# Transformer block: pooling and convolution mixer, cross-attention, top-4 mixture of experts

A Trainium2 kernel in raw Bass, and a series of changes to it. Each change is traced through the code, then its result is given.

The kernel runs one block on 256 tokens: a pooling and gated convolution mixer, cross-attention to `mem`, a mixture of 32 experts with four per token, and a final normalisation. Each engine has its own instruction stream, and counted semaphores order them; the large weights stream through the 16 slots of `ring`, released by `chunks_used`. For the experts, `place` holds a token's 1-based rank within each expert, or 0 where the expert was not picked. `select` compares it with `slot_no` to build the one-hot `sel`, by which the Tensor engine gathers tokens into 64 slots, and `selg`, which carries the gates for the scatter back into `h_rows`. A first pass visits every expert once, and `more_rounds` reopens, with a shift, those whose count exceeds what the earlier passes served.

## The inputs

The reference program's inputs, by name, type and shape:

~~~text
x: float32 [1, 256, 1024]
mem: float32 [1, 256, 1024]
g_mix: float32 [1, 1024]
w_in: float32 [1, 1024, 2048]
w_pool: float32 [1, 4, 128, 128]
pool_scale: float32 [1, 512]
conv_w: float32 [1, 3, 512]
w_out: float32 [1, 1024, 1024]
g_xattn: float32 [1, 1024]
g_mem: float32 [1, 1024]
w_q: float32 [1, 1024, 1024]
w_k: float32 [1, 1024, 1024]
w_v: float32 [1, 1024, 1024]
w_o: float32 [1, 1024, 1024]
g_moe: float32 [1, 1024]
w_router: float32 [1, 1024, 32]
b_router: float32 [1, 32]
w_gate_up: float32 [1, 32, 1024, 2048]
b_gate_up: float32 [1, 32, 2048]
w_down: float32 [1, 32, 1024, 1024]
b_down: float32 [1, 32, 1024]
g_final: float32 [1024]
~~~

## The kernel

This version passes the check below. Parts that the changes do not touch are left out, as marked.

~~~python
from contextlib import ExitStack
import numpy as np
import concourse.bass as bass
from concourse import mybir
F32 = mybir.dt.float32
I32 = mybir.dt.int32
ALU = mybir.AluOpType
ACT = mybir.ActivationFunctionType
AX = mybir.AxisListType
P = 128
D = 1024
KC = D // P
SEQ = 256
TC = SEQ // P
HALF = 512
GROUPS = 4
WINDOWS = (2, 4, 8, 16)
PAD = max(WINDOWS)
CONV_K = 3
HEADS = 4
HEAD_DIM = D // HEADS
E = 32
TOP_K = 4
CAP = 64
LOAD = 32
ROUNDS = SEQ // LOAD
LIMIT = 7.0
ALPHA = 1.702
EPS = 1e-5
FAR = 1e30
RING = 16
CHUNK = 2048
UNROLL = 4
PER_EXPERT = 12
W_IN_ORDER = (0, 1, 4, 6, 2, 5, 7, 3)
FRONT = 8 + 5 * 4
ROW_MIX, ROW_XATTN, ROW_MEM, ROW_MOE, ROW_POOL, ROW_CONV, ROW_ROUTER = 0, 8, 16, 24, 32, 36, 48
N_ROWS = 49
A_USES = ["u0", "u1", "C0", "v0", "B0", "C1", "v1", "B1", "k0", "pool0", "k1", "pool1", "k2", "k3",
          "q0", "s0", "q1", "s1", "q2", "s2", "q3", "s3", "o0", "o1", "o2", "o3", "logits"]
T_USES = [["x0", "x2", "mem0", "mem2", "h0", "h2", "P0", "P2", "g0", "g2", "route"],
          ["vec", "x1", "x3", "mem1", "mem3", "h1", "h3", "P1", "P3", "g1", "g3"]]
def a_use(name):
    return A_USES.index(name)
def t_use(name):
    b = 0 if name in T_USES[0] else 1
    return b, T_USES[b].index(name) + 1
def program(nc, x, mem, g_mix, w_in, w_pool, pool_scale, conv_w, w_out, g_xattn, g_mem, w_q, w_k,
            w_v, w_o, g_moe, w_router, b_router, w_gate_up, b_gate_up, w_down, b_down, g_final, out):
    with ExitStack() as ctx:
        def sb(name, shape, dt=F32):
            return ctx.enter_context(nc.sbuf_tensor(name, shape, dt))
        def sem(name):
            return ctx.enter_context(nc.semaphore(name))
        ring = sb("ring", [P, RING, CHUNK])
        h_rows = sb("h_rows", [P, TC, D])
        n_rows = sb("n_rows", [P, TC, D])
        hnT = sb("hnT", [P, KC, SEQ])
        mem_rows = sb("mem_rows", [P, TC, D])
        mnT = sb("mnT", [P, KC, SEQ])
        kT = sb("kT", [P, KC, SEQ])
        v_rows = sb("v_rows", [P, TC, D])
        mixT = sb("mixT", [P, KC, SEQ])
        c_buf = sb("c_buf", [P, 2, SEQ])
        z_pad = sb("z_pad", [P, 2, 2 + SEQ])
        z_acc = sb("z_acc", [P, SEQ])
        ident = sb("ident", [P, P])
        tri = sb("tri", [P, P])
        ones = sb("ones", [P, P])
        slot_no = sb("slot_no", [P, CAP])
        count_r = sb("count_r", [P, PAD])
        vec_rows = sb("vec_rows", [N_ROWS, P])
# ... lines 73 to 86 left out
        place = sb("place", [P, TC, E + 1])
        cnt_i = sb("cnt_i", [1, E], I32)
        most_f = sb("most_f", [1, 1])
        most_i = sb("most_i", [1, 1], I32)
        def flat(t):
            return t[:].rearrange("p a b -> p (a b)")
        u_pad = flat(v_rows)[:, 0:GROUPS * (PAD + SEQ)].rearrange("p (g t) -> p g t", g=GROUPS)
        win = [flat(v_rows)[:, 1088 + 272 * i:1360 + 272 * i] for i in range(2)]
        early = flat(v_rows)[:, 1632:1632 + PAD]
        qT = mixT
        probs = flat(mem_rows).rearrange("p (c h m) -> p c h m", c=TC, h=HEADS)
        probsT = flat(mnT).rearrange("p (h c t) -> p h c t", h=HEADS, c=TC)
        oT = hnT
        xg_sb = flat(mem_rows)[:, 0:512]
        xT = [flat(mem_rows)[:, 512 * (1 + i):512 * (2 + i)] for i in range(2)]
        g_sb = flat(mem_rows)[:, 1536:1792]
        glu, lin, sig, act = (flat(mnT)[:, 512 * i:512 * (i + 1)] for i in range(4))
        bgu_sb = flat(kT)[0:E, :]
        actT = flat(v_rows)[:, 0:512]
        y_sb = flat(v_rows)[:, 512:1024]
        gfin = flat(v_rows)[:, 1024:2048]
        bdn_sb = flat(mixT)[0:E, 0:D]
        sel = flat(mixT)[:, 1024:1152].rearrange("p (c s) -> p c s", c=TC)
        selg = [flat(mixT)[:, 1152 + 256 * i:1408 + 256 * i].rearrange("p (c d s) -> p c d s", c=TC, d=2)
                for i in range(2)]
        onehot = [flat(mixT)[0:E, 1664 + 64 * i:1728 + 64 * i] for i in range(2)]
        ps = ctx.enter_context(nc.psum_tensor("ps", [P, 8, HALF], F32))
        bank_row = (2, 3, 4, 5)
        bank_t = (6, 7)
        bank_xg, bank_y = 2, 3
        slot_full = [sem(f"slot_full{i}") for i in range(RING)]
        x_in, mem_in, vec_in, wp_in, wr_in, bgu_in, bdn_in, gfin_in = (
            sem(n) for n in ("x_in", "mem_in", "vec_in", "wp_in", "wr_in", "bgu_in", "bdn_in", "gfin_in"))
        chunks_used = sem("chunks_used")
        cleared, consts = sem("cleared"), sem("consts")
        a_full, a_free = sem("a_full"), [sem("a_free0"), sem("a_free1")]
        t_full, t_free = [sem("t_full0"), sem("t_full1")], [sem("t_free0"), sem("t_free1")]
        row_full, row_free = sem("row_full"), sem("row_free")
        squares, root, scaled = sem("squares"), sem("root"), sem("scaled")
        var_ready = sem("var_ready")
        mixed = sem("mixed")
        pooled = sem("pooled")
        c_done, z_used = sem("c_done"), sem("z_used")
        h_added = sem("h_added")
        neg_max, exps, probs_ok = sem("neg_max"), sem("exps"), sem("probs_ok")
        log_rows, route_neg, route_exp, masked = sem("log_rows"), sem("route_neg"), sem("route_exp"), sem("masked")
        ranked, routed = sem("ranked"), sem("routed")
        link = sem("link")
        step_link = sem("step_link")
        onehot_ok, sel_ok, selg_ok = sem("onehot_ok"), sem("sel_ok"), sem("selg_ok")
        xg_full, xg_ok, xT_full, xT_ok = sem("xg_full"), sem("xg_ok"), sem("xT_full"), sem("xT_ok")
        gT_full, g_ok = sem("gT_full"), sem("g_ok")
        glu_ok, sig_ok, act_ok = sem("glu_ok"), sem("sig_ok"), sem("act_ok")
        aT_full, aT_ok, y_ok = sem("aT_full"), sem("aT_ok"), sem("y_ok")
        sc_full, sc_added = sem("sc_full"), sem("sc_added")
        end_ready, end_link, stored = sem("end_ready"), sem("end_link"), sem("stored")
        end_var, end_root, end_out = sem("end_var"), sem("end_root"), sem("end_out")
        block = ctx.enter_context(nc.Block())
        def columns(w, c):
            return w[0].rearrange("(k p) n -> p k n", p=P)[:, :, 256 * c:256 * (c + 1)]
        def rows(w, c):
            return w[0, 256 * c:256 * (c + 1), :].rearrange("(a p) n -> p a n", p=P)
        front = [("w_in", columns(w_in, b)) for b in W_IN_ORDER]
        front += [("w_k", columns(w_k, c)) for c in range(4)]
        front += [("w_out", rows(w_out, c)) for c in range(4)]
        front += [("w_v", rows(w_v, c)) for c in range(4)]
        front += [("w_q", columns(w_q, c)) for c in range(4)]
        front += [("w_o", rows(w_o, c)) for c in range(4)]
        first = {name: [n for n, _ in front].index(name) for name in ("w_in", "w_k", "w_out", "w_v", "w_q", "w_o")}
        assert len(front) == FRONT and UNROLL * PER_EXPERT % RING == 0
        def chunk(q):
            return ring[:, q % RING, :]
        def full(eng, q):
            eng.wait_ge(slot_full[q % RING], 16 * (q // RING + 1))
        others = [n for n in A_USES if n[0] not in "uCvBkq"]
        chunk_of = {n: first["w_in"] + i for i, n in enumerate(("u0", "u1", "C0", "v0", "B0", "C1", "v1", "B1"))}
        chunk_of.update({f"{m}{h}": first[f"w_{m}"] + h for m in "kq" for h in range(4)})
        def a_complete(eng, name):
            if name in chunk_of:
                eng.wait_ge(chunks_used, chunk_of[name] + 1)
            else:
                eng.wait_ge(a_full, others.index(name) + 1)
            return ps[:, a_use(name) % 2, :], a_free[a_use(name) % 2]
        def row_complete(eng, use, r):
            if r < 3:
                eng.wait_ge(row_full, 3 * ("w_out", "w_v", "w_o").index(use) + r + 1)
            else:
                eng.wait_ge(chunks_used, first[use] + 4)
        total = FRONT + E * PER_EXPERT
        def expert_source(e, c):
            if c < 8:
                return w_gate_up[0, bass.ds(e, 1), P * c:P * (c + 1), :].rearrange("o p n -> p (o n)")
            return w_down[0, bass.ds(e, 1), 256 * (c - 8):256 * (c - 7), :].rearrange("o (a p) n -> p (o a) n", p=P)
        def expert_target(slot, c):
            return ring[:, slot, :] if c < 8 else ring[:, slot, :].rearrange("p (a n) -> p a n", a=2)
        def more_rounds(eng, body):
            k_reg = eng.alloc_register(f"rounds_{eng.engine.name}")
            eng.reg_mov(k_reg, 0)
            eng.wait_ge(routed, 1)
            with eng.If(eng.value_load(most_i[0:1, 0:1], min_val=0, max_val=SEQ) > LOAD):
                for b in range(1, ROUNDS):
                    with eng.Fori(0, E) as e:
                        with eng.If(eng.value_load(cnt_i[0:1, bass.ds(e, 1)], min_val=0, max_val=SEQ) > LOAD * b):
                            k = eng.snap(k_reg, min_val=0, max_val=SEQ * TOP_K // LOAD)
                            body(b, e, k)
                            eng.reg_add(k_reg, k_reg, 1)
            return eng.snap(k_reg, min_val=0, max_val=SEQ * TOP_K // LOAD)
        @block.sync
        def _(sp):
            sp.dma_start(h_rows[:], x[0].rearrange("(c p) d -> p c d", p=P)).then_inc(x_in, 16)
            for q, (_, src) in enumerate(front):
                if q == 2:
                    sp.dma_start(mem_rows[:], mem[0].rearrange("(c p) d -> p c d", p=P)).then_inc(mem_in, 16)
                if q >= RING:
                    sp.wait_ge(chunks_used, q - RING + 1)
                dst = chunk(q).rearrange("p (k n) -> p k n", k=src.shape[1])
                sp.dma_start(dst, src).then_inc(slot_full[q % RING], 16)
            with sp.Fori(0, E // UNROLL) as turn:
                e0 = turn * UNROLL
                for i in range(UNROLL * PER_EXPERT):
                    sp.wait_ge(chunks_used, e0 * PER_EXPERT + (FRONT + i - RING + 1))
                    slot = (FRONT + i) % RING
                    sp.dma_start(expert_target(slot, i % PER_EXPERT),
                                 expert_source(e0 + i // PER_EXPERT, i % PER_EXPERT)).then_inc(slot_full[slot], 16)
            def load_again(b, e, k):
                sp.wait_ge(chunks_used, k * PER_EXPERT + total)
                for c in range(PER_EXPERT):
                    sp.dma_start(expert_target(c, c), expert_source(e, c)).then_inc(slot_full[c], 16)
            more_rounds(sp, load_again)
            for c in range(TC):
                sp.wait_ge(end_out, c + 1)
                sp.dma_start(out[0, P * c:P * (c + 1), :], n_rows[:, c, :]).then_inc(stored, 16)
            sp.wait_ge(stored, 16 * TC)
        @block.gpsimd
        def _(pool):
            pool.memset(vec_rows[:], 0.0).then_inc(cleared, 1)
            pool.memset(ident[:], 0.0).then_inc(cleared, 1)
            pool.memset(tri[:], 1.0).then_inc(cleared, 1)
            pool.wait_ge(cleared, 3)
            rows_of = [(ROW_MIX, g_mix[0].rearrange("(c p) -> c p", p=P)),
                       (ROW_XATTN, g_xattn[0].rearrange("(c p) -> c p", p=P)),
                       (ROW_MEM, g_mem[0].rearrange("(c p) -> c p", p=P)),
                       (ROW_MOE, g_moe[0].rearrange("(c p) -> c p", p=P)),
                       (ROW_POOL, pool_scale[0].rearrange("(c p) -> c p", p=P)),
                       (ROW_CONV, conv_w[0].rearrange("k (c p) -> (k c) p", p=P))]
            for r, src in rows_of:
                pool.dma_start(vec_rows[r:r + src.shape[0], :], src).then_inc(vec_in, 16)
            pool.dma_start(vec_rows[ROW_ROUTER:ROW_ROUTER + 1, 0:E], b_router).then_inc(vec_in, 16)
            pool.affine_select(out=ident[:], in_=ident[:], compare_op=ALU.not_equal, fill=1.0, base=0,
                               pattern=[[-1, P]], channel_multiplier=1).then_inc(consts, 1)
            pool.affine_select(out=tri[:], in_=tri[:], compare_op=ALU.is_gt, fill=0.0, base=0,
                               pattern=[[1, P]], channel_multiplier=-1).then_inc(consts, 1)
            pool.memset(ones[:], 1.0).then_inc(consts, 1)
            pool.memset(u_pad[:, :, 0:PAD], 0.0).then_inc(consts, 1)
            pool.memset(z_pad[:, :, 0:2], 0.0).then_inc(consts, 1)
            pool.iota(count_r[:], pattern=[[1, PAD]], base=1, channel_multiplier=0,
                      allow_small_or_imprecise_dtypes=True).then_inc(consts, 1)
            pool.iota(slot_no[:], pattern=[[1, CAP]], base=1, channel_multiplier=0,
                      allow_small_or_imprecise_dtypes=True).then_inc(consts, 1)
            pool.wait_ge(consts, 7)
            pool.memset(slot_no[:, LOAD:], -5000.0)
            pool.memset(gate[:, :, E:E + 1], 0.0).then_inc(consts, 1)
            pool.memset(place[:, :, E:E + 1], 0.0).then_inc(consts, 1)
            pool.memset(lg[:, :, E:E + 8], -FAR).then_inc(consts, 1)
            pool.memset(picks[:, :, TOP_K:8], -FAR).then_inc(consts, 1)
            pool.dma_start(wp_sb[:], w_pool[0].rearrange("g c d -> c g d")).then_inc(wp_in, 16)
            pool.dma_start(wr_sb[:], w_router[0].rearrange("(k p) e -> p k e", p=P)).then_inc(wr_in, 16)
            a_complete(pool, "s3")
            pool.dma_start(bgu_sb, b_gate_up[0]).then_inc(bgu_in, 16)
            pool.dma_start(bdn_sb, b_down[0]).then_inc(bdn_in, 16)
            a_complete(pool, "o3")
            pool.dma_start(gfin, g_final.partition_broadcast(P)).then_inc(gfin_in, 16)
        N_CONSTS = 11
        @block.tensor
        def _(pe):
            def t_begin(name):
                b, n = t_use(name)
                if n > 1:
                    pe.wait_ge(t_free[b], n - 1)
                return ps[:, bank_t[b], :], t_full[b]
            def transpose_rows(name, src, pair):
                bank, done = t_begin(f"{name}{pair}")
                for c in range(2):
                    for t in range(TC):
                        k = 2 * pair + c
                        mm = pe.transpose(bank[:, c * SEQ + t * P:c * SEQ + (t + 1) * P],
                                          src[:, t, k * P:(k + 1) * P], ident[:])
                mm.then_inc(done, 1)
            def a_begin(name):
                n = a_use(name)
                if n >= 2:
                    pe.wait_ge(a_free[n % 2], n // 2)
                return ps[:, n % 2, :]
            def project_columns(name, q, src):
                bank = a_begin(name)
                full(pe, q)
                w = chunk(q).rearrange("p (k n) -> p k n", k=KC)
                for f in range(2):
                    for k in range(KC):
                        mm = pe.matmul(bank[:, f * SEQ:(f + 1) * SEQ], w[:, k, f * P:(f + 1) * P], src[:, k, :],
                                       start=(k == 0), stop=(k == KC - 1), skip_group_check=True)
                mm.then_inc(chunks_used, 1)
            def project_rows(q0, c, srcT):
                full(pe, q0 + c)
                w = chunk(q0 + c).rearrange("p (a n) -> p a n", a=2)
                for r in range(4):
                    t, half = r // 2, r % 2
# ... lines 294 to 300 left out
                mm.then_inc(chunks_used, 1)
            pe.wait_ge(consts, 1)
            pe.wait_ge(vec_in, 16 * 7)
            bank, done = t_begin("vec")
# ... lines 305 to 317 left out
            def pool_product(i):
                bank = a_begin(f"pool{i}")
                pe.wait_ge(pooled, 2 * (i + 1))
                if i == 0:
                    pe.wait_ge(wp_in, 16)
                for g in range(2):
                    mm = pe.matmul(bank[:, g * SEQ:(g + 1) * SEQ], wp_sb[:, 2 * i + g, :], u_pad[:, 2 * i + g, PAD:],
                                   start=True, stop=True, skip_group_check=True)
                mm.then_inc(a_full, 1)
# ... lines 327 to 344 left out
            def query(h):
                project_columns(f"q{h}", first["w_q"] + h, hnT)
            def scores(h):
                bank = a_begin(f"s{h}")
                pe.wait_ge(a_free[a_use(f"q{h}") % 2], a_use(f"q{h}") // 2 + 1)
                if h == 0:
                    pe.wait_ge(a_free[a_use("k3") % 2], a_use("k3") // 2 + 1)
                    pe.wait_ge(a_free[a_use("k2") % 2], a_use("k2") // 2 + 1)
                for t in range(TC):
                    for a in range(2):
                        mm = pe.matmul(bank[:, t * SEQ:(t + 1) * SEQ], qT[:, 2 * h + a, t * P:(t + 1) * P],
                                       kT[:, 2 * h + a, :], start=(a == 0), stop=(a == 1), skip_group_check=True)
                mm.then_inc(a_full, 1)
            def turn_probs(h):
                bank, done = t_begin(f"P{h}")
                pe.wait_ge(probs_ok, h + 1)
                for m in range(TC):
                    for t in range(TC):
                        mm = pe.transpose(bank[:, m * SEQ + t * P:m * SEQ + (t + 1) * P],
                                          probs[:, t, h, m * P:(m + 1) * P], ident[:])
                mm.then_inc(done, 1)
# ... lines 366 to 377 left out
            def project_head(h):
                n = a_use(f"o{h}")
                pe.wait_ge(a_free[n % 2], n // 2 + 1)
                project_rows(first["w_o"], h, oT)
# ... lines 382 to 403 left out
            pe.wait_ge(masked, TC)
            pe.wait_ge(consts, N_CONSTS)
            bank = ps[:, 0, :]
            pe.matmul(bank[:, 0:E], tri[:], mask[:, 0, :], start=True, stop=True, skip_group_check=True)
# ... lines 408 to 412 left out
            def gather(s):
                pe.wait_ge(sel_ok, s + 1)
                for t in range(TC):
                    for half in range(2):
                        mm = pe.matmul(ps[CAP * half:CAP * (half + 1), bank_xg, :], sel[:, t, :],
                                       n_rows[:, t, half * HALF:(half + 1) * HALF], start=(t == 0), stop=(t == TC - 1),
                                       skip_group_check=True)
                mm.then_inc(xg_full, 1)
            def turn_tokens(s):
                pe.wait_ge(xg_ok, s + 1)
                for j in range(4):
                    mm = pe.transpose(ps[:, bank_t[0], j * P:(j + 1) * P], xg_sb[:, j * P:(j + 1) * P], ident[:])
                mm.then_inc(xT_full, 1)
            def gate_up(s, par, wait_chunk, ahead=1):
                pe.wait_ge(xT_ok, s + ahead)
                pe.wait_ge(onehot_ok, s + ahead)
                for bank in range(2):
                    for half in range(2):
                        pe.matmul(ps[CAP * half:CAP * (half + 1), bank, :], onehot[par],
                                  bgu_sb[:, bank * D + half * HALF:bank * D + (half + 1) * HALF], start=True, stop=False,
                                  skip_group_check=True)
                for k in range(KC):
                    w = wait_chunk(k)
                    lhsT = xT[par][:, (k % 4) * P + CAP * (k // 4):(k % 4) * P + CAP * (k // 4 + 1)]
                    for bank in range(2):
                        for half in range(2):
                            mm = pe.matmul(ps[CAP * half:CAP * (half + 1), bank, :], lhsT,
                                           w[:, bank * D + half * HALF:bank * D + (half + 1) * HALF], start=False,
                                           stop=(k == KC - 1), skip_group_check=True)
                    mm.then_inc(chunks_used, 1)
            def turn_gates(s, par, ahead=1):
                pe.wait_ge(selg_ok, s + ahead)
                for t in range(TC):
                    mm = pe.transpose(ps[:, bank_t[1], t * P:(t + 1) * P],
                                      selg[par][:, t, :, :].rearrange("p d s -> p (d s)"), ident[:])
                mm.then_inc(gT_full, 1)
            def turn_act(s):
                pe.wait_ge(act_ok, s + 1)
                pe.wait_ge(g_ok, s + 1)
                for j in range(4):
                    mm = pe.transpose(ps[:, bank_t[1], j * P:(j + 1) * P], act[:, j * P:(j + 1) * P], ident[:])
                mm.then_inc(aT_full, 1)
            def down(s, par, wait_chunk):
                for half in range(2):
                    pe.matmul(ps[CAP * half:CAP * (half + 1), bank_y, :], onehot[par],
                              bdn_sb[:, half * HALF:(half + 1) * HALF], start=True, stop=False, skip_group_check=True)
                pe.wait_ge(aT_ok, s + 1)
                for c in range(8, PER_EXPERT):
                    w = wait_chunk(c)
                    for a in range(2):
                        k = 2 * (c - 8) + a
                        lhsT = actT[:, (k % 4) * P + CAP * (k // 4):(k % 4) * P + CAP * (k // 4 + 1)]
                        for half in range(2):
                            mm = pe.matmul(ps[CAP * half:CAP * (half + 1), bank_y, :], lhsT,
                                           w[:, a * D + half * HALF:a * D + (half + 1) * HALF], start=False,
                                           stop=(k == KC - 1), skip_group_check=True)
                    mm.then_inc(chunks_used, 1)
            def scatter(s):
                pe.wait_ge(y_ok, s + 1)
                for t in range(TC):
                    for half in range(2):
                        rws = slice(CAP * half, CAP * (half + 1))
                        mm = pe.matmul(ps[:, (4 if t == 0 else 2) + half, :], g_sb[rws, t * P:(t + 1) * P],
                                       y_sb[rws, :], start=True, stop=True, skip_group_check=True)
                    mm.then_inc(sc_full, 1)
# ... lines 478 to 480 left out
            pe.wait_ge(bdn_in, 16)
            with pe.Fori(0, E // UNROLL) as turn:
                e0 = turn * UNROLL
                for u in range(UNROLL):
                    def ring_chunk(c, u=u):
                        q = FRONT + u * PER_EXPERT + c
                        uses = UNROLL * PER_EXPERT // RING
                        pe.wait_ge(slot_full[q % RING], e0 * (16 * uses // UNROLL) + 16 * (q // RING + 1))
                        return ring[:, q % RING, :]
                    s = e0 + u
                    gate_up(s, u % 2, ring_chunk)
# ... lines 492 to 497 left out
            def again(b, e, k):
                s = k + E
                def ring_chunk(c):
                    uses = (total - 1 - c) // RING + 1
                    pe.wait_ge(slot_full[c], k * 16 + 16 * (uses + 1))
                    return ring[:, c, :]
                gather(s + 1)
                turn_tokens(s + 1)
                gate_up(s, 0, ring_chunk, ahead=2)
                turn_gates(s, 0, ahead=2)
                turn_act(s)
                down(s, 0, ring_chunk)
                scatter(s)
            more_rounds(pe, again)
        @block.scalar
        def _(act_e):
            def copy(dst, src, done):
                act_e.activation(dst, src, ACT.Copy).then_inc(done, 1)
            def squares_of(src, junk):
                for c in range(TC):
                    act_e.activation(junk[:, c, :], src[:, c, :], ACT.Square,
                                     accum_out=stat[:, 0, c:c + 1]).then_inc(squares, 1)
            def root_of(n):
                act_e.wait_ge(var_ready, n)
                act_e.activation(stat[:, 2, :], stat[:, 1, :], ACT.Sqrt).then_inc(root, 1)
            def t_out(name, fn):
                b, n = t_use(name)
                act_e.wait_ge(t_full[b], n)
                fn(ps[:, bank_t[b], :], t_free[b])
            def with_gain(dst, row, pair):
                def fn(bank, done):
                    for c in range(2):
                        k = 2 * pair + c
                        ins = act_e.activation(dst[:, k, :], bank[:, c * SEQ:(c + 1) * SEQ], ACT.Copy,
                                               scale=vec[:, row + k:row + k + 1])
                    ins.then_inc(done, 1)
                return fn
            def a_out(name, dst):
                bank, done = a_complete(act_e, name)
                copy(dst, bank.rearrange("p (a b) -> p a b", a=2), done)
# ... lines 538 to 568 left out
            def softmax(h):
                n = a_use(f"s{h}")
                act_e.wait_ge(neg_max, h + 1)
                for t in range(TC):
                    ins = act_e.activation(probs[:, t, h, :], ps[:, n % 2, t * SEQ:(t + 1) * SEQ], ACT.Exp,
                                           bias=smax[:, 1, h, t:t + 1], scale=HEAD_DIM ** -0.5,
                                           accum_out=smax[:, 2, h, t:t + 1])
                    ins.then_inc(exps, 1)
                act_e.wait_ge(exps, TC * (h + 1))
                act_e.sem_inc(a_free[n % 2], 1)
            def out_head(h):
                a_out(f"o{h}", oT[:, 2 * h:2 * h + 2, :])
            def turned(h):
                t_out(f"P{h}", lambda bank, done: copy(probsT[:, h, :, :], bank.rearrange("p (c t) -> p c t", c=TC), done))
# ... lines 583 to 597 left out
            def tokens_out(s):
                act_e.wait_ge(xg_full, s + 1)
                copy(xg_sb, ps[:, bank_xg, :], xg_ok)
            def sigmoid(s):
                act_e.wait_ge(glu_ok, s + 1)
                act_e.activation(sig, glu, ACT.Sigmoid, scale=ALPHA).then_inc(sig_ok, 1)
            def gates_out(s):
                act_e.wait_ge(gT_full, s + 1)
                copy(g_sb, ps[:, bank_t[1], 0:SEQ], g_ok)
            def act_out(s):
                act_e.wait_ge(aT_full, s + 1)
                copy(actT, ps[:, bank_t[1], :], aT_ok)
            def y_out(s):
                act_e.wait_ge(chunks_used, s * PER_EXPERT + (FRONT + PER_EXPERT))
                copy(y_sb, ps[:, bank_y, :], y_ok)
            tokens_out(0)
            with act_e.Fori(0, E) as s:
                sigmoid(s)
                tokens_out(s + 1)
# ... lines 617 to 619 left out
            def again(b, e, k):
                s = k + E
                tokens_out(s + 1)
                sigmoid(s)
                gates_out(s)
                act_out(s)
                y_out(s)
# ... lines 627 to 635 left out
        def _(dve):
            links = [0]
            def linked(ins):
                links[0] += 1
                ins.then_inc(link, 1)
                dve.wait_ge(link, links[0])
            def variance():
                return dve.tensor_scalar(stat[:, 1, :], stat[:, 0, :], 1.0 / D, EPS, ALU.mult, ALU.add)
            def newton(ln):
                ln(dve.reciprocal(stat[:, 3, :], stat[:, 2, :]))
                ln(dve.tensor_tensor(stat[:, 4, :], stat[:, 3, :], stat[:, 3, :], ALU.mult))
                ln(dve.tensor_tensor(stat[:, 4, :], stat[:, 4, :], stat[:, 1, :], ALU.mult))
                ln(dve.tensor_scalar(stat[:, 4, :], stat[:, 4, :], -0.5, 1.5, ALU.mult, ALU.add))
                ln(dve.tensor_tensor(stat[:, 3, :], stat[:, 3, :], stat[:, 4, :], ALU.mult))
            def normalise(n, src, dst):
                dve.wait_ge(squares, TC * n)
                variance().then_inc(var_ready, 1)
                dve.wait_ge(root, n)
                newton(linked)
                linked(dve.tensor_scalar(dst[:, 0, :], src[:, 0, :], stat[:, 3, 0:1], None, ALU.mult))
                dve.tensor_scalar(dst[:, 1, :], src[:, 1, :], stat[:, 3, 1:2], None, ALU.mult).then_inc(scaled, 1)
                dve.wait_ge(scaled, n)
            def t_with_gain(name, dst, row, pair):
                b, n = t_use(f"{name}{pair}")
                dve.wait_ge(t_full[b], n)
                gain = vec[:, row + 2 * pair:row + 2 * pair + 2].unsqueeze(2).broadcast_to([P, 2, SEQ])
                dve.tensor_tensor(dst[:, 2 * pair:2 * pair + 2, :],
                                  ps[:, bank_t[b], :].rearrange("p (c t) -> p c t", c=2), gain,
                                  ALU.mult).then_inc(t_free[b], 1)
# ... lines 665 to 669 left out
            normalise(2, mem_rows, mem_rows)
            dve.wait_ge(consts, N_CONSTS)
            linked(dve.reciprocal(count_r[:], count_r[:]))
            t_with_gain("mem", mnT, ROW_MEM, 0)
# ... lines 674 to 689 left out
            for i in range(2):
# ... lines 691 to 698 left out
                for a in range(2):
                    def tap(k):
                        r = ROW_CONV + GROUPS * k + 2 * i + a
                        return vec[:, r:r + 1]
                    linked(dve.tensor_scalar(z_acc[:], z_pad[:, a, 2:], tap(2), None, ALU.mult))
                    for k in (1, 0):
# ... lines 705 to 710 left out
            for i in range(2):
                bank, done = a_complete(dve, f"pool{i}")
                for a in range(2):
                    g = 2 * i + a
# ... lines 715 to 718 left out
            def add_rows(use):
                for r in range(4):
                    row_complete(dve, use, r)
                    part = h_rows[:, r // 2, (r % 2) * HALF:(r % 2 + 1) * HALF]
                    dve.tensor_tensor(part, ps[:, bank_row[r], :], part, ALU.add).then_inc(h_added, 1)
# ... lines 724 to 729 left out
            def largest(h):
                bank, _ = a_complete(dve, f"s{h}")
                linked(dve.tensor_reduce(smax[:, 0, h, :], bank.rearrange("p (c m) -> p c m", c=TC), AX.X, ALU.max))
                dve.tensor_scalar(smax[:, 1, h, :], smax[:, 0, h, :], -HEAD_DIM ** -0.5, None, ALU.mult).then_inc(neg_max, 1)
            def scale_probs(h):
                dve.wait_ge(exps, TC * (h + 1))
                linked(dve.reciprocal(smax[:, 3, h, :], smax[:, 2, h, :]))
                linked(dve.tensor_scalar(probs[:, 0, h, :], probs[:, 0, h, :], smax[:, 3, h, 0:1], None, ALU.mult))
                dve.tensor_scalar(probs[:, 1, h, :], probs[:, 1, h, :], smax[:, 3, h, 1:2], None, ALU.mult).then_inc(probs_ok, 1)
            def turned(h):
                b, n = t_use(f"P{h}")
                dve.wait_ge(t_full[b], n)
                dve.tensor_copy(probsT[:, h, :, :], ps[:, bank_t[b], :].rearrange("p (c t) -> p c t", c=TC)).then_inc(t_free[b], 1)
            largest(0), scale_probs(0), largest(1), scale_probs(1), turned(0)
            largest(2), scale_probs(2), largest(3), scale_probs(3), turned(2)
            add_rows("w_o")
            dve.wait_ge(h_added, 8)
            normalise(4, h_rows, n_rows)
            t_with_gain("g", hnT, ROW_MOE, 0)
            t_with_gain("g", hnT, ROW_MOE, 2)
            bank, done = a_complete(dve, "logits")
            dve.tensor_scalar(logT[:], bank[0:E, 0:SEQ], vec[0:E, ROW_ROUTER:ROW_ROUTER + 1], None, ALU.add).then_inc(done, 1)
            dve.wait_ge(t_full[0], t_use("route")[1])
            linked(dve.tensor_copy(lg[:, :, 0:E], ps[:, bank_t[0], 0:TC * E].rearrange("p (c e) -> p c e", c=TC)))
            for t in range(TC):
                linked(dve.max(top[:, t, :], lg[:, t, 0:E]))
            dve.tensor_scalar(small[:, 0, :], top[:, :, 0], -1.0, None, ALU.mult).then_inc(route_neg, 1)
            linked(dve.tensor_copy(picks[:, :, 0:TOP_K], top[:, :, 0:TOP_K]))
            for t in range(TC):
                linked(dve.match_replace(marked[:, t, :], picks[:, t, :], lg[:, t, :], FAR))
                dve.tensor_scalar(mask[:, t, :], marked[:, t, 0:E], FAR, None, ALU.is_equal).then_inc(masked, 1)
            dve.wait_ge(masked, TC)
            dve.wait_ge(route_exp, TC)
            for t in range(TC):
                linked(dve.scalar_tensor_tensor(out=gate[:, t, 0:E], in0=ex[:, t, :], scalar=1.0, in1=mask[:, t, :],
                                                op0=ALU.mult, op1=ALU.mult, accum_out=small[:, 1, t:t + 1]))
            linked(dve.reciprocal(small[:, 2, :], small[:, 1, :]))
            for t in range(TC):
                linked(dve.tensor_scalar(gate[:, t, 0:E], gate[:, t, 0:E], small[:, 2, t:t + 1], None, ALU.mult))
            dve.wait_ge(ranked, 1)
            ranks = ps[:, 0, 0:TC * E].rearrange("p (c e) -> p c e", c=TC)
            linked(dve.scalar_tensor_tensor(out=place[:, :, 0:E], in0=ranks, scalar=1.0, in1=mask[:], op0=ALU.add, op1=ALU.mult))
            counts = ps[0:1, 0, 2 * E:3 * E]
            linked(dve.tensor_copy(cnt_i[:], counts))
            linked(dve.tensor_reduce(most_f[:], counts, AX.X, ALU.max))
            dve.tensor_copy(most_i[:], most_f[:]).then_inc(routed, 1)
            def select(s, e, par, shift=0):
                dve.tensor_copy(onehot[par], ident[0:E, bass.ds(e, 1)].broadcast_to([E, CAP])).then_inc(onehot_ok, 1)
                at = place[:, :, bass.ds(e, 1)].broadcast_to([P, TC, CAP])
                slots = slot_no[:].unsqueeze(1).broadcast_to([P, TC, CAP])
                if shift:
                    dve.scalar_tensor_tensor(out=sel, in0=at, scalar=float(shift), in1=slots, op0=ALU.subtract,
                                             op1=ALU.is_equal).then_inc(sel_ok, 1)
                else:
                    dve.tensor_tensor(sel, slots, at, ALU.is_equal).then_inc(sel_ok, 1)
                dve.wait_ge(sel_ok, s + 1)
                for d in range(2):
                    ins = dve.tensor_tensor(selg[par][:, :, d, :], sel,
                                            gate[:, :, bass.ds(e, 1)].broadcast_to([P, TC, CAP]), ALU.mult)
                ins.then_inc(selg_ok, 1)
                dve.wait_ge(selg_ok, s + 1)
            def tokens_out(s, par):
                dve.wait_ge(xT_full, s + 1)
                gain = vec[:, ROW_MOE:ROW_MOE + KC].rearrange("p (h j) -> p j h", h=2).unsqueeze(3).broadcast_to([P, 4, 2, CAP])
                dve.tensor_tensor(xT[par].rearrange("p (j h s) -> p j h s", j=4, h=2),
                                  ps[:, bank_t[0], :].rearrange("p (j h s) -> p j h s", j=4, h=2), gain,
                                  ALU.mult).then_inc(xT_ok, 1)
            def activate(s):
                dve.wait_ge(chunks_used, s * PER_EXPERT + (FRONT + KC))
                dve.tensor_scalar(glu, ps[:, 0, :], LIMIT, None, ALU.min).then_inc(glu_ok, 1)
                dve.tensor_scalar(lin, ps[:, 1, :], LIMIT, -LIMIT, ALU.min, ALU.max).then_inc(step_link, 1)
                dve.wait_ge(glu_ok, s + 1)
                dve.wait_ge(step_link, s * 2 + 1)
                dve.scalar_tensor_tensor(out=lin, in0=lin, scalar=1.0, in1=glu, op0=ALU.add, op1=ALU.mult).then_inc(step_link, 1)
                dve.wait_ge(step_link, s * 2 + 2)
                dve.wait_ge(sig_ok, s + 1)
                dve.tensor_tensor(act, lin, sig, ALU.mult).then_inc(act_ok, 1)
            def add_back(s):
                for t in range(TC):
                    b = 4 if t == 0 else 2
                    dve.wait_ge(sc_full, s * TC + t + 1)
                    dve.tensor_tensor(h_rows[:, t, :].rearrange("p (a n) -> p a n", a=2), ps[:, b:b + 2, :],
                                      h_rows[:, t, :].rearrange("p (a n) -> p a n", a=2), ALU.add).then_inc(sc_added, 1)
                dve.wait_ge(sc_added, s * TC + TC)
            dve.wait_ge(routed, 1)
            select(0, 0, 0)
            tokens_out(0, 0)
            with dve.Fori(0, E // UNROLL) as turn:
                e0 = turn * UNROLL
                for u in range(UNROLL):
                    s = e0 + u
                    select(s + 1, s + 1, (u + 1) % 2)
                    activate(s)
                    tokens_out(s + 1, (u + 1) % 2)
                    add_back(s)
            def again(b, e, k):
                s = k + E
                select(s + 1, e, 0, shift=LOAD * b)
                tokens_out(s + 1, 0)
                activate(s)
                add_back(s)
            more_rounds(dve, again)
            dve.sem_inc(end_ready, 1)
            ends = [0]
            def end_linked(ins):
                ends[0] += 1
                ins.then_inc(end_link, 1)
                dve.wait_ge(end_link, ends[0])
            dve.wait_ge(end_ready, 1 + TC)
            variance().then_inc(end_var, 1)
            dve.wait_ge(end_root, 1)
            newton(end_linked)
            dve.wait_ge(gfin_in, 16)
            for c in range(TC):
                dve.scalar_tensor_tensor(out=n_rows[:, c, :], in0=h_rows[:, c, :], scalar=stat[:, 3, c:c + 1], in1=gfin,
                                         op0=ALU.mult, op1=ALU.mult).then_inc(end_out, 1)
_INS = ["x", "mem", "g_mix", "w_in", "w_pool", "pool_scale", "conv_w", "w_out", "g_xattn", "g_mem", "w_q", "w_k", "w_v",
        "w_o", "g_moe", "w_router", "b_router", "w_gate_up", "b_gate_up", "w_down", "b_down", "g_final"]
def kernel(**inputs):
    import concourse.bacc as bacc
    from concourse.bass_utils import run_bass_kernel_spmd
    nc = bacc.Bacc("TRN2", target_bir_lowering=False, num_devices=1)
    arrays, args = {}, []
    for name in _INS:
        a = np.ascontiguousarray(inputs[name])
        arrays[f"in_{name}"] = a
        args.append(nc.dram_tensor(f"in_{name}", a.shape, mybir.dt.from_np(a.dtype), kind="ExternalInput").ap())
    out = nc.dram_tensor("out_h", (1, SEQ, D), F32, kind="ExternalOutput").ap()
    program(nc, *args, out)
    r = run_bass_kernel_spmd(nc, [arrays], core_ids=[0])
    return r.results[0]["out_h"]
~~~

## The check

Each version is built for the chip and then run in the instruction-level simulator with its race detector on. The run must end, and the outputs must be finite and agree with the reference within bounds. A version can fail by a data race (a PSUM bank conflict among them), a semaphore race, a deadlock, NaN or inf, wrong values, a read of memory that it has not written, or a refusal by the build. The simulator fills memory that was never written with NaN and refuses most reads of bytes that still belong to an earlier tile.

## Change 1, to the kernel above

~~~diff
--- before.py
+++ after.py
@@ -183,14 +183,14 @@
             k_reg = eng.alloc_register(f"rounds_{eng.engine.name}")
             eng.reg_mov(k_reg, 0)
             eng.wait_ge(routed, 1)
-            with eng.If(eng.value_load(most_i[0:1, 0:1], min_val=0, max_val=SEQ) > LOAD):
+            with eng.If(eng.value_load(most_i[0:1, 0:1], min_val=0, max_val=SEQ) > CAP):
                 for b in range(1, ROUNDS):
                     with eng.Fori(0, E) as e:
-                        with eng.If(eng.value_load(cnt_i[0:1, bass.ds(e, 1)], min_val=0, max_val=SEQ) > LOAD * b):
-                            k = eng.snap(k_reg, min_val=0, max_val=SEQ * TOP_K // LOAD)
+                        with eng.If(eng.value_load(cnt_i[0:1, bass.ds(e, 1)], min_val=0, max_val=SEQ) > CAP * b):
+                            k = eng.snap(k_reg, min_val=0, max_val=SEQ * TOP_K // CAP)
                             body(b, e, k)
                             eng.reg_add(k_reg, k_reg, 1)
-            return eng.snap(k_reg, min_val=0, max_val=SEQ * TOP_K // LOAD)
+            return eng.snap(k_reg, min_val=0, max_val=SEQ * TOP_K // CAP)
         @block.sync
         def _(sp):
             sp.dma_start(h_rows[:], x[0].rearrange("(c p) d -> p c d", p=P)).then_inc(x_in, 16)
~~~

The change replaces `LOAD` by `CAP` in the two conditions of `more_rounds` and in the bounds given to `snap`. Two things are to be checked: whether the rounds run serve every token that the live columns of `slot_no` and the shift `LOAD * b` leave over, and whether `k_reg` stays within `SEQ * TOP_K // CAP` on every engine.

Columns 0 to 31 of `slot_no` hold 1 to 32 and the others -5000.0, so the first pass serves places 1 to 32 of each expert. `again` still calls `select(s + 1, e, 0, shift=LOAD * b)`, whose round b serves places 32b + 1 to 32b + 32. Only round 1 can serve places 33 to 64, and `more_rounds` now opens it for counts above 64. An expert with 33 to 64 tokens gets no further round; one with 65 to 128 gets round 1 alone and leaves its places from 65.

`k_reg` counts the rounds run. For an expert with count c above 0, the values b >= 1 with 64b < c number fewer than c / 64. The counts sum to 256 * 4 = 1024, so the total stays below 16, the bound given to `snap`. Each engine that calls `more_rounds` tests the same `cnt_i`, so the counts agree.

The picks average 32 per expert, so any unevenness puts an expert past 32. Its tokens beyond the served places miss that expert's output in `h_rows`.

Verdict: it gives wrong values.

Result: the version gave wrong values.

~~~text
output 0 (1, 256, 1024): relative error 1.690e-01 (under 2e-2 is asked for); farthest at (0, 231, 783): 1.4409286975860596 for -1.830739974975586
~~~

## Change 2, to the kernel above

~~~diff
--- before.py
+++ after.py
@@ -183,14 +183,14 @@
             k_reg = eng.alloc_register(f"rounds_{eng.engine.name}")
             eng.reg_mov(k_reg, 0)
             eng.wait_ge(routed, 1)
-            with eng.If(eng.value_load(most_i[0:1, 0:1], min_val=0, max_val=SEQ) > LOAD):
+            with eng.If(eng.value_load(most_i[0:1, 0:1], min_val=0, max_val=SEQ) > CAP):
                 for b in range(1, ROUNDS):
                     with eng.Fori(0, E) as e:
-                        with eng.If(eng.value_load(cnt_i[0:1, bass.ds(e, 1)], min_val=0, max_val=SEQ) > LOAD * b):
-                            k = eng.snap(k_reg, min_val=0, max_val=SEQ * TOP_K // LOAD)
+                        with eng.If(eng.value_load(cnt_i[0:1, bass.ds(e, 1)], min_val=0, max_val=SEQ) > CAP * b):
+                            k = eng.snap(k_reg, min_val=0, max_val=SEQ * TOP_K // CAP)
                             body(b, e, k)
                             eng.reg_add(k_reg, k_reg, 1)
-            return eng.snap(k_reg, min_val=0, max_val=SEQ * TOP_K // LOAD)
+            return eng.snap(k_reg, min_val=0, max_val=SEQ * TOP_K // CAP)
         @block.sync
         def _(sp):
             sp.dma_start(h_rows[:], x[0].rearrange("(c p) d -> p c d", p=P)).then_inc(x_in, 16)
@@ -243,8 +243,6 @@
                       allow_small_or_imprecise_dtypes=True).then_inc(consts, 1)
             pool.iota(slot_no[:], pattern=[[1, CAP]], base=1, channel_multiplier=0,
                       allow_small_or_imprecise_dtypes=True).then_inc(consts, 1)
-            pool.wait_ge(consts, 7)
-            pool.memset(slot_no[:, LOAD:], -5000.0)
             pool.memset(gate[:, :, E:E + 1], 0.0).then_inc(consts, 1)
             pool.memset(place[:, :, E:E + 1], 0.0).then_inc(consts, 1)
             pool.memset(lg[:, :, E:E + 8], -FAR).then_inc(consts, 1)
@@ -824,7 +822,7 @@
                     add_back(s)
             def again(b, e, k):
                 s = k + E
-                select(s + 1, e, 0, shift=LOAD * b)
+                select(s + 1, e, 0, shift=CAP * b)
                 tokens_out(s + 1, 0)
                 activate(s)
                 add_back(s)
~~~

The change puts `CAP` for `LOAD` in `more_rounds` and in the shift of `again`, and deletes the filler memset of `slot_no` with the `consts` wait before it. Two things are to be checked: whether first pass and later rounds together match each nonzero `place` value to exactly one `slot_no` column, and whether everything after the deleted wait is ordered by the remaining `consts` waits.

`slot_no` now keeps what `pool.iota(slot_no[:], ...)` writes, 1 to 64 in 64 columns. The unshifted pass serves places 1 to 64. Round b compares `place - 64 * b`, serves places 64b + 1 to 64b + 64, and opens for counts above `CAP * b`, which is when such places exist. Counts end at 256, so rounds 1 to 3 suffice and the conditions of rounds 4 to 7 never hold. A place of 0 gives 0 or -64b, which no column holds. Each nonzero place therefore meets one column once, and the rounds total less than 1024 / 64 = 16.

The deleted memset carried no increment. Seven `consts` increments come before it and four after, still `N_CONSTS = 11`. Its wait separated two writes of `slot_no`, and only the iota remains. The memsets that follow write `gate`, `place`, `lg` and `picks`, which none of the seven earlier instructions touches. The Vector engine waits for all 11 before it reads `slot_no`, and the Tensor engine for all 11 before the rank matmul.

Verdict: it passes the check.

Result: the version passed the check.

## Change 3, on top of change 2

This one passes the check and is taken as given; later changes start from it.

~~~diff
--- before.py
+++ after.py
@@ -22,8 +22,7 @@
 E = 32
 TOP_K = 4
 CAP = 64
-LOAD = 32
-ROUNDS = SEQ // LOAD
+ROUNDS = SEQ // CAP
 LIMIT = 7.0
 ALPHA = 1.702
 EPS = 1e-5
@@ -136,7 +135,7 @@
         onehot_ok, sel_ok, selg_ok = sem("onehot_ok"), sem("sel_ok"), sem("selg_ok")
         xg_full, xg_ok, xT_full, xT_ok = sem("xg_full"), sem("xg_ok"), sem("xT_full"), sem("xT_ok")
         gT_full, g_ok = sem("gT_full"), sem("g_ok")
-        glu_ok, sig_ok, act_ok = sem("glu_ok"), sem("sig_ok"), sem("act_ok")
+        gu_full, glu_ok, sig_ok, act_ok = sem("gu_full"), sem("glu_ok"), sem("sig_ok"), sem("act_ok")
         aT_full, aT_ok, y_ok = sem("aT_full"), sem("aT_ok"), sem("y_ok")
         sc_full, sc_added = sem("sc_full"), sem("sc_added")
         end_ready, end_link, stored = sem("end_ready"), sem("end_link"), sem("stored")
~~~

## Change 4, on top of change 3

~~~diff
--- before.py
+++ after.py
@@ -135,7 +135,7 @@
         onehot_ok, sel_ok, selg_ok = sem("onehot_ok"), sem("sel_ok"), sem("selg_ok")
         xg_full, xg_ok, xT_full, xT_ok = sem("xg_full"), sem("xg_ok"), sem("xT_full"), sem("xT_ok")
         gT_full, g_ok = sem("gT_full"), sem("g_ok")
-        gu_full, glu_ok, sig_ok, act_ok = sem("gu_full"), sem("glu_ok"), sem("sig_ok"), sem("act_ok")
+        glu_ok, sig_ok, act_ok = sem("glu_ok"), sem("sig_ok"), sem("act_ok")
         aT_full, aT_ok, y_ok = sem("aT_full"), sem("aT_ok"), sem("y_ok")
         sc_full, sc_added = sem("sc_full"), sem("sc_added")
         end_ready, end_link, stored = sem("end_ready"), sem("end_link"), sem("stored")
@@ -784,7 +784,6 @@
                     ins = dve.tensor_tensor(selg[par][:, :, d, :], sel,
                                             gate[:, :, bass.ds(e, 1)].broadcast_to([P, TC, CAP]), ALU.mult)
                 ins.then_inc(selg_ok, 1)
-                dve.wait_ge(selg_ok, s + 1)
             def tokens_out(s, par):
                 dve.wait_ge(xT_full, s + 1)
                 gain = vec[:, ROW_MOE:ROW_MOE + KC].rearrange("p (h j) -> p j h", h=2).unsqueeze(3).broadcast_to([P, 4, 2, CAP])
~~~

The change deletes the semaphore `gu_full` and the Vector engine's own wait on `selg_ok` at the end of `select`. Two things are to be checked: whether the next write of `sel` is ordered after the products into `selg` have read it, and whether `turn_gates` reads both halves of `selg[par]` after they are written and before they are rewritten.

`select(0, 0, 0)` writes `sel`, waits for `sel_ok`, and issues two `dve.tensor_tensor` products that read `sel`; the second increments `selg_ok`. `tokens_out(0, 0)` then waits for `xT_full`. That count comes through `gather`, which waits for `sel_ok`, then `xg_full`, `xg_ok` and `turn_tokens`, so it proves that `sel` was written and gathered, but nothing about the products. The loop's first `select(1, 1, 1)` rewrites the same single `sel`. No wait on `selg_ok` stands on the Vector engine between the second product's read and that write, so the overwrite is unordered.

`turn_gates` keeps `pe.wait_ge(selg_ok, s + ahead)`, so it reads `selg[par]` after the writes. `add_back(s)` follows `scatter(s)`, which depends on `g_ok` and `gT_full`, so `select(s + 2)` rewrites that `selg[par]` later. This place holds.

The Trainium skill calls the Vector queue a strict FIFO, and the same-engine data hazard it measures there is a read after a write. What breaks here is the race detector's demand for a completion wait, on `mixT`, which holds `sel`.

Verdict: it fails with a data race.

Result: the version failed with a data race.

~~~text
RaceCondition: Single-core race (core 0)
WRITE(mixT) without proper synchronization with prior op READ(mixT) which is DVE instruction #138, but this WRITE is only synchronized with DVE instructions through #136.
Prior Instruction I-2848 : DVE TensorTensor out=[dt.float32@mixT_set+1216:[[2048, 128], [128, 2], [1, 64]]] in=[dt.float32@mixT_set+1024:[[2048, 128], [1, 128]], dt.float32@gate_set:[[66, 128], [33, 2], [0, 64]]] op=AluOpType.mult  update:S[selg_ok]++1
Current Instruction I-2865 : DVE TensorTensor out=[dt.float32@mixT_set+1024:[[2048, 128], [1, 128]]] in=[dt.float32@slot_no_set:[[64, 128], [0, 2], [1, 64]], dt.float32@place_set:R[DVE_tmp_2866][[66, 128], [33, 2], [0, 64]]] op=AluOpType.is_equal  update:S[sel_ok]++1
~~~
